# A change to a kernel

A Trainium2 kernel in Tile for eight cores. Each change is traced through the code before it is run; then its result is given, and at the end why.

## The inputs

From the reference program:

~~~python
D_MODEL = 1024
BATCH = 1
SEQ = 512
DEPTH = 2
GRID_W = 64
CTX_LEN = 256
HEAD_DIM = 64
BRANCH_W = 256
N_BRANCH = 4
A_Q_HEADS = 4
A_KV_HEADS = 2
D_Q_HEADS = 4
D_KV_HEADS = 2
FNET_GROUPS = 4
SGU_GROUPS = 4
GROUP_W = 64
CHUNK = 128
Q_BLOCK = 128
WINDOW = 128
ROPE_BASE = 10000.0
EPS = 1e-6
KV_W = 128
IN_SIZES = (BRANCH_W, KV_W, KV_W, BRANCH_W,
            BRANCH_W, KV_W, KV_W, BRANCH_W,
            BRANCH_W, BRANCH_W,
            BRANCH_W, BRANCH_W, BRANCH_W)
IN_W = 9 * BRANCH_W + 4 * KV_W
kernel_name = "hybrid_prefix_dit_block"
_drawn_inputs = setup_float32
def setup_float32(seed: int = 0) -> dict:
    key = jax.random.key(0)
    ks = jax.random.split(key, 24)
    f32 = jnp.float32
    nrm = lambda k, shape, s: jax.random.normal(k, shape, f32) * s
    return {
        'x': nrm(ks[0], (BATCH, SEQ, D_MODEL), 1.0),
        'c': nrm(ks[1], (BATCH, D_MODEL), 1.0),
        'ctx': nrm(ks[2], (BATCH, CTX_LEN, D_MODEL), 1.0),
        'c_ctx': nrm(ks[3], (D_MODEL,), 1.0),
        'norm_w': 1.0 + nrm(ks[4], (DEPTH, D_MODEL), 0.02),
        'w_ada': nrm(ks[5], (DEPTH, D_MODEL, 3 * D_MODEL), 0.5 * D_MODEL ** -0.5),
        'b_ada': nrm(ks[6], (DEPTH, 3 * D_MODEL), 0.02),
        'w_in': nrm(ks[7], (DEPTH, D_MODEL, IN_W), D_MODEL ** -0.5),
        'qn_a': 1.0 + nrm(ks[8], (DEPTH, HEAD_DIM), 0.02),
        'kn_a': 1.0 + nrm(ks[9], (DEPTH, HEAD_DIM), 0.02),
        'qn_d': 1.0 + nrm(ks[10], (DEPTH, HEAD_DIM), 0.02),
        'kn_d': 1.0 + nrm(ks[11], (DEPTH, HEAD_DIM), 0.02),
        'sink_d': nrm(ks[12], (DEPTH, D_Q_HEADS), 0.5),
        'w_fnet': nrm(ks[13], (DEPTH, FNET_GROUPS, GROUP_W, GROUP_W), GROUP_W ** -0.5),
        'w_sp': nrm(ks[14], (DEPTH, SGU_GROUPS, CHUNK, CHUNK), CHUNK ** -0.5),
        'b_sp': 1.0 + nrm(ks[15], (DEPTH, SGU_GROUPS, CHUNK), 0.02),
        'w_br': nrm(ks[16], (DEPTH, N_BRANCH, BRANCH_W, D_MODEL), BRANCH_W ** -0.5),
        'w_merge': nrm(ks[17], (DEPTH, D_MODEL, N_BRANCH * D_MODEL), D_MODEL ** -0.5),
        'b_merge': nrm(ks[18], (DEPTH, N_BRANCH * D_MODEL), 0.02),
        'w_out': nrm(ks[19], (DEPTH, D_MODEL, D_MODEL), D_MODEL ** -0.5),
    }
def setup_float32(seed=0):
    import zlib
    import numpy as np
    out = dict(_drawn_inputs(seed))
    spreads = {}
    factors = {'ctx': 5.779,
     'norm_w': 8.0,
     'b_ada': 3.632,
     'qn_a': 8.0,
     'kn_a': 8.0,
     'qn_d': 8.0,
     'kn_d': 8.0,
     'sink_d': 8.0,
     'b_sp': 8.0,
     'b_merge': 8.0}
    for name, (base, spread) in spreads.items():
        noise = np.random.default_rng([zlib.crc32(name.encode()), seed]).standard_normal(out[name].shape)
        drawn = base * np.exp(spread * noise) if base else spread * noise
        out[name] = jnp.asarray(drawn.astype(out[name].dtype))
    for name, factor in factors.items():
        out[name] = (out[name] * factor).astype(out[name].dtype)
    return out
def setup_inputs():
    return {k: jnp.asarray(v).astype(jnp.bfloat16) for k, v in setup_float32(0).items()}
~~~

## The kernel

This version passes the check below. Parts that the changes do not touch are left out, as marked.

~~~python
import numpy as np
import ml_dtypes
import concourse.bass as bass
from concourse import mybir
from contextlib import ExitStack
BF = mybir.dt.bfloat16
F16 = mybir.dt.float16
F32 = mybir.dt.float32
ACT = mybir.ActivationFunctionType
ALU = mybir.AluOpType
AX = mybir.AxisListType
GROUPS = [list(range(8))]
# ... lines 13 to 22 left out
def _tables():
# ... lines 24 to 31 left out
    tok = np.arange(512)
# ... lines 33 to 74 left out
def _body(tc, ins, outs, es):
    nc = tc.nc
    out = outs[0]
    mm = nc.tensor.matmul
    act = nc.scalar.activation
    V_ = nc.vector
    tabs = {k: nc.inline_tensor(np.ascontiguousarray(v), name="tab_" + k) for k, v in _tables().items()}
    SYNC = mybir.DependencyInfo(mybir.DependencyClass.Sync, mybir.DependencyReason.DATA)
    gate = [None]
    P = es.enter_context(tc.sbuf_pool(name="persist", bufs=1))
# ... lines 85 to 92 stand in the diff
            tc.add_manual_dep(i.ins, gate[0].ins.name, SYNC, reason="load behind an exchange")
        return i
    def load(name, shape, dt, src, eng=None):
        t = P.tile(shape, dt, name=name)
        ld(t[:], src, eng)
        return t
    def psbig():
# ... lines 100 to 109 stand in the diff
    crow = P.tile([16, 128], BF, name="crow")
    ld(crow[0:8, :], ins["c"][0].rearrange("(k p) -> k p", p=128), nc.scalar)
    ld(crow[8:16, :], ins["c_ctx"][:].rearrange("(k p) -> k p", p=128), nc.gpsimd)
    vecs = P.tile([22, 128], BF, name="vecs")
    ld(vecs[0:6, :], ins["b_ada"][:, :].rearrange("l (j p) -> (l j) p", p=128), nc.scalar)
    ld(vecs[6:22, :], ins["norm_w"][:, :].rearrange("l (j p) -> (l j) p", p=128), nc.scalar)
    nc.scalar.preload_act_table_set("natural_log_exp_and_others")
    eye_b = load("eye_b", [128, 128], BF, tabs["eye_b"][:, :])
# ... lines 118 to 153 left out
        for dst, off, n in parts[lo:hi]:
            ld(win[l][:, :, dst:dst + n], v[:, :, bass.ds(off, n)])
    load_win(0, 0, 2)
    eps = P.tile([128, 1], F32, name="eps")
# ... lines 158 to 164 left out
    blk = P.tile([128, 128], BF, name="blk")
# ... lines 166 to 169 left out
    modt = [P.tile([128, 24, 2], F32, name=f"mod{l}") for l in range(2)]
    Hx = P.tile([128, 8, 512], F16, name="Hx")
    Hc = P.tile([128, 8, 256], F16, name="Hc")
    H = (Hx, Hc)
# ... lines 174 to 178 left out
    PARTS = ((64, 0), (32, 1))
    cca = tc.collective(replica_groups=GROUPS, shared_outs=[modt[0][:]], sems=1, stream="a")
    cc = cca.__enter__()
    pc = pssm()
    mm(pc[:, 0:16], lhsT=crow[:], rhs=eye_b[0:16, 0:16], start=True, stop=True)
    th = W.tile([128, 16], F32, name="th")
    V_.tensor_scalar(out=th[:], in0=pc[:, 0:16], scalar1=-1.0, scalar2=80.0, op0=ALU.mult, op1=ALU.min)
    act(out=th[:], in_=th[:], func=ACT.Exp)
    V_.tensor_scalar(out=th[:], in0=th[:], scalar1=1.0, scalar2=None, op0=ALU.add)
# ... lines 188 to 194 stand in the diff
    mm(pv_[:, 0:22], lhsT=vecs[:], rhs=eye_b[0:22, 0:22], start=True, stop=True)
# ... lines 196 to 202 stand in the diff
    def mod_own(l):
        pm = pssm()
        for k in range(8):
            for j in range(3):
                mm(pm[:, 2 * j:2 * j + 2], lhsT=wada[l][:, k, 128 * j:128 * j + 128], rhs=scT[:, k::8],
                   start=(k == 0 and j == 0), stop=(k == 7), skip_group_check=True)
        mine = W.tile([128, 3, 2], F32, name="modmine")
        i = V_.tensor_add(mine[:], pm[:, 0:6].rearrange("p (j c) -> p j c", c=2), vt[:, 3 * l:3 * l + 3].unsqueeze(2).to_broadcast([128, 3, 2]))
        return mine, i
    def mod_send(cc, i, l, mine):
        bcast(cc, i, modt[l][:].rearrange("p (R j) c -> p R (j c)", R=8), mine[:].rearrange("p j c -> p (j c)"), repeat="R p f -> S p R f")(modt[l][:])
    def mod_cols(l):
        a = P.tile([128, 8, 2], F32, name=f"acol{l}")
        V_.scalar_tensor_tensor(out=a[:], in0=modt[l][:, 8:16, :], scalar=1.0, in1=vt[:, 6 + 8 * l:14 + 8 * l].unsqueeze(2).to_broadcast([128, 8, 2]),
                                op0=ALU.add, op1=ALU.mult)
        acol[l] = a
    class Norm:
        def __init__(self, T, j):
            self.T, self.j = T, j
            self.sq = W.tile([128, 8, T], BF, name=f"sq{j}")
            self.rs = W.tile([128, T], F32, name=f"rs{j}")
            self.xa = W.tile([128, 8, T], F32, name=f"xa{j}")
            self.h = W.tile([128, 8, T], F16, name=f"hown{j}")
        def square(self, x, half):
            s = slice(4 * half, 4 * half + 4)
# ... lines 228 to 234 stand in the diff
            act(out=self.rs[:], in_=self.ps[:, 0:self.T], func=ACT.Ln, bias=eps[:])
            act(out=self.rs[:], in_=self.rs[:], func=ACT.Exp, scale=-0.5)
        def scale(self, x, l, half):
            s = slice(4 * half, 4 * half + 4)
            nc.gpsimd.tensor_mul(self.xa[:, s, :], x[:, s, :], acol[l][:, s, self.j:self.j + 1].to_broadcast([128, 4, self.T]))
        def times(self, half, x=None):
            s = slice(4 * half, 4 * half + 4)
            V_.tensor_mul(self.xa[:, s, :], (self.xa if x is None else x)[:, s, :], self.rs[:].unsqueeze(1).to_broadcast([128, 4, self.T]))
# ... lines 243 to 246 left out
    xh = P.tile([128, 6, 1024], F16, name="xh")
# ... lines 248 to 250 left out
        V_.tensor_scalar(out=xh[:, m, :], in0=xtm[:, m, :], scalar1=ssq[:, m:m + 1], scalar2=None, op0=ALU.mult)
    act(out=junk_a[:], in_=xtm[:, 0, :], func=ACT.Square, accum_out=ssq[:, 0:1])
    mine, mi = mod_own(0)
    mod_send(cc, 0, 0, mine)
    def sumsq_v(m):
        V_.scalar_tensor_tensor(out=junk_v[:], in0=xtm[:, m, :], scalar=1.0, in1=xtm[:, m, :], op0=ALU.mult, op1=ALU.mult, accum_out=ssq[:, m:m + 1])
# ... lines 257 to 267 left out
    gate[0] = mi
# ... lines 269 to 274 left out
    ld(vec2[0:8, :], ins["b_merge"][:, :].rearrange("l (j p) -> (l j) p", p=128), nc.gpsimd)
    ld(vec2[8:10, 0:64], ins["qn_a"][:, :], nc.gpsimd)
    ld(vec2[8:10, 64:128], ins["kn_a"][:, :], nc.gpsimd)
    ld(vec2[10:12, 0:64], ins["qn_d"][:, :], nc.gpsimd)
    ld(vec2[10:12, 64:128], ins["kn_d"][:, :], nc.gpsimd)
    ld(vec2[12:14, :], ins["b_sp"][:, bass.ds(grp, 1), :].rearrange("l o p -> (l o) p"))
# ... lines 281 to 298 stand in the diff
    nc.gpsimd.memset(kT[64:128, :], 0.0)
    nc.gpsimd.memset(kT[96:97, :], 64.0)
    wmg = [None, None]
    def load_wmg(l):
        t = P.tile([128, 8, 512], BF, name=f"wmg{l}")
        v = ins["w_merge"][l].rearrange("(k p) f -> p k f", p=128)
        for h in range(4):
            ld(t[:, 2 * h:2 * h + 2, :], v[:, 2 * h:2 * h + 2, :])
        wmg[l] = t
    wbr = [None, None]
    wout = [None, None]
    def load_wbr(l):
        t = P.tile([128, 8, 1024], BF, name="wbr")
        v = ins["w_br"][l].rearrange("b w d -> (b w) d")
        ad = v[0:512, :].rearrange("(R j q) d -> j R q d", R=8, j=4, q=16)
        for j in range(4):
            ld(t[:, j, :], ad[j])
        for b in (2, 3):
            bc = v[256 * b:256 * b + 256, :].rearrange("(R j q) d -> j R q d", R=8, j=2, q=16)
# ... lines 318 to 331 stand in the diff
    ld(sk8[:], ins["sink_d"][:, :].rearrange("(o l) h -> o l h", o=1).to_broadcast([128, 2, 4]))
    xin = P.tile([96, 1024], BF, name="xin")
    load_wmg(0)
    ld(xin[0:64, :], ins["x"][0, bass.ds(pid * 64, 64), :])
    ld(xin[64:96, :], ins["ctx"][0, bass.ds(pid * 32, 32), :])
    load_wada(1, 4)
    wsp = P.tile([128, 2, 128], BF, name="wsp")
    ld(wsp[:], ins["w_sp"][:, bass.ds(grp, 1), :, :].rearrange("l o p q -> p (l o) q"))
    wfn = P.tile([64, 2, 32], BF, name="wfn")
    ld(wfn[:], ins["w_fnet"][:, bass.ds(grp, 1), :, bass.ds((pid % 2) * 32, 32)].rearrange("l o p q -> p (l o) q"))
    dftx = P.tile([128, 2, 4, 512], F16, name="dftx")
    dfv = tabs["dftx"][:, :].rearrange("p (a m n) -> p a m n", a=2, m=4)
    for a in range(2):
        for m in range(2):
            ld(dftx[:, a, 2 * m:2 * m + 2, :], dfv[:, a, 2 * m:2 * m + 2, :])
# ... lines 347 to 352 stand in the diff
    sinT = ctab[:, T_SIN:T_SIN + 512]
    cosw, rotw, wcol, skc, wspT, cw = [], [], [], [], [None, None], [None, None]
    hbm = P.tile([128, 8], F32, name="hbm")
    sel32 = P.tile([128, 8], F32, name="sel32")
    RAW = P.tile([128, 6, 193], BF, name="RAW")
    G_ = nc.gpsimd
# ... lines 359 to 364 stand in the diff
        V_.tensor_copy(vt[:, 22:36], pv2[:, 0:14])
        wc = P.tile([128, 2], F32, name="wcol")
        wt_ = W.tile([128, 2], F32, name="wtmp")
        V_.tensor_scalar(out=wc[:], in0=vt[:, 30:32], scalar1=sel32[:, 1:2], scalar2=sel32[:, 7:8], op0=ALU.mult, op1=ALU.mult)
        V_.tensor_scalar(out=wt_[:], in0=vt[:, 32:34], scalar1=sel32[:, 0:1], scalar2=sel32[:, 7:8], op0=ALU.mult, op1=ALU.mult)
        V_.tensor_add(wc[:], wc[:], wt_[:])
        for l in range(2):
            wcol.append(wc[:, l:l + 1])
# ... lines 373 to 387 left out
    def tables_mix(l, pw):
        mm(pw[:, 0:128], lhsT=wsp[:, l, :], rhs=eye_b[:], start=True, stop=True)
        mm(pw[:, 128:160], lhsT=ctab[0:64, T_DFC:T_DFC + 128], rhs=wfn[:, l, :], start=True, stop=True)
        wt = P.tile([128, 160], BF, name=f"wspT{l}")
        V_.tensor_copy(wt[:], pw[:, 0:160])
        wspT[l] = wt[:, 0:128]
        cw[l] = wt[:, 128:160]
    def htile(m, k):
        return Hx[:, k, 128 * m:128 * m + 128] if m < 4 else Hc[:, k, 128 * (m - 4):128 * (m - 4) + 128]
    def proj(dst, w, c0, j, ks=range(8)):
        for k in ks:
            mm(dst, lhsT=w[:, k, c0:c0 + 128], rhs=H[j][:, k, :], start=(k == 0), stop=(k == 7))
    YR = [None, None]
    GR = [None, None]
    class Gates:
        def __init__(self, l, j, cc, sem0):
            self.l, self.j, self.T = l, j, 64 if j == 0 else 32
            self.Gt = W.tile([128, 4, 8, self.T], BF, name=f"Gt{j}")
            self.cc, self.sem0 = cc, sem0
            self.gen = self._run()
            self.left = 32 if j == 0 else 32
        def _run(self):
# ... lines 410 to 429 stand in the diff
                    return
    class Merge:
        def __init__(self, l, j, Z):
            self.l, self.j, self.T, self.Z = l, j, 64 if j == 0 else 32, Z
        def y(self, c, ps, o0):
            l, j, T = self.l, self.j, self.T
            Y = YR[j]
            first = [o0 == 0, o0 == 0]
            def one(b, hh, lhsT, rhs, stop):
                o = 512 * (b % 2) + o0 + T * (2 * (b // 2) + hh)
                mm(ps[:, o:o + T], lhsT=lhsT, rhs=rhs, start=first[b % 2], stop=stop, skip_group_check=True)
                first[b % 2] = False
            for hh in range(2):
                d0 = 512 * hh + 128 * c
                for b in (2, 3):
                    for q in range(2):
                        one(b, hh, wbr[l][:, 2 * b + q, d0:d0 + 128], Y[:, 2 * b + q, :], q == 1)
            for hh in range(2):
                d0 = 512 * hh + 128 * c
                for q in range(4):
                    for b in range(2):
                        one(b, hh, wbr[l][64 * b:64 * b + 64, q, d0:d0 + 128], Y[64 * b:64 * b + 64, q, :], q == 3)
        def gate1(self, c):
# ... lines 453 to 459 stand in the diff
                act(out=ye[:].rearrange("p b s f -> p b (s f)"), in_=ps[:].rearrange("p (b f) -> p b f", b=2)[:, :, o0:o0 + 4 * T], func=ACT.Copy)
                V_.tensor_mul(pr[:], g, ye[:])
            else:
# ... lines 463 to 469 stand in the diff
            self.l, self.w = l, win[l]
            self.sq = W.tile([128, 768], BF, name="qsq")
            self.rq = W.tile([128, 768], F32, name="rq")
            self.qn = W.tile([128, 768], F16, name="qn")
# ... lines 474 to 476 left out
            self.mx = W.tile([128, 6], F32, name="mx")
            self.m16 = W.tile([128, 6], F16, name="m16")
            self.es = W.tile([128, 6], F32, name="es")
            self.den = W.tile([128, 6], F32, name="den")
            self.on = W.tile([128, 6, 64], F16, name="on")
            self.oc = W.tile([128, 6, 32], BF, name="oc")
            self.Gs = W.tile([128, 768], BF, name="Gs")
        def square(self, a, b):
            act(out=self.sq[:, a:b], in_=self.qk[:, a:b], func=ACT.Square)
        def sums(self, a, b):
            mm(self.ss[:, a:b], lhsT=blk[:], rhs=self.sq[:, a:b], start=True, stop=True)
        def rstd(self, a, b):
            act(out=self.rq[:, a:b], in_=self.ss[:, a:b], func=ACT.Ln, bias=eps[:])
            act(out=self.rq[:, a:b], in_=self.rq[:, a:b], func=ACT.Exp, scale=-0.5)
# ... lines 491 to 497 stand in the diff
            t2 = W.tile([128, 512], F16, name="t2")
            V_.tensor_mul(t1[:], self.qn[:, 0:512], cosw[self.l][:])
            V_.tensor_mul(t2[:], self.pr[:], sinT)
            V_.tensor_add(kT[0:64, 0:512], t1[64:128, :], t2[64:128, :])
            V_.tensor_add(qT[0:64, 0:512], t1[0:64, :], t2[0:64, :])
        def ctx_k(self):
# ... lines 504 to 520 stand in the diff
            lo = 0
            q = qT[:, 128 * i:128 * i + 128]
            if i < 4:
                mm(ps[:, 0:512], lhsT=q, rhs=kT[:, 0:512], start=True, stop=False)
                if i > 0:
                    mm(ps[:, 128 * (i - 1):128 * i], lhsT=eye_h[:], rhs=mask[:, 0:128], start=False, stop=(i == 3))
                if i < 3:
                    mm(ps[:, 128 * (i + 1):128 * (i + 2)], lhsT=eye_h[:], rhs=mask[:, 128:256], start=False, stop=True)
            else:
                lo = 512
            mm(ps[:, 512:768], lhsT=q, rhs=kT[:, 512:768], start=True, stop=True)
            V_.reduce_max(self.mx[:, i:i + 1], ps[:, lo:768], axis=AX.X)
        def smax_x(self, i):
            ps = psbig()
            q = qT[:, 128 * i:128 * i + 128]
            mm(ps[:, 0:512], lhsT=q, rhs=kT[:, 0:512], start=True, stop=False)
            if i > 0:
                mm(ps[:, 128 * (i - 1):128 * i], lhsT=eye_h[:], rhs=mask[:, 0:128], start=False, stop=(i == 3))
            if i < 3:
# ... lines 540 to 551 stand in the diff
            for i in range(lo, hi):
                o = 128 * (i - base)
                mm(pm[96:97, o:o + 128], lhsT=self.m16[:, i:i + 1], rhs=eye_h[:], start=True, stop=True, tile_position=(0, 96))
# ... lines 555 to 561 stand in the diff
            for m in range(n):
                for a in range(2):
                    mm(G[64 * a:64 * a + 64, 0:T], lhsT=RAW[:, m0 + m, 0:64], rhs=d[:, a, m, :], start=(m == 0), stop=(m == n - 1))
            return G
        def dft_out(self, G, j):
            a, b = ((0, 512), (512, 768))[j]
            act(out=self.Gs[:, a:b], in_=G[:, 0:b - a], func=ACT.Copy)
# ... lines 569 to 586 left out
        def sgu(self, ps, lo, hi):
            n = 32 * (hi - lo)
            mm(ps[:, 0:n].rearrange("p (m c) -> p m c", c=32), lhsT=wspT[self.l], rhs=self.UV[:, lo:hi, 0:32], start=True, stop=True)
            V_.scalar_tensor_tensor(out=self.oc[:, lo:hi, :], in0=ps[:, 0:n].rearrange("p (m c) -> p m c", c=32), scalar=vt[:, 34 + self.l:35 + self.l],
                                    in1=self.UV[:, lo:hi, 32:64], op0=ALU.add, op1=ALU.mult)
        def out_mix(self, O, lo, hi):
            n = 128 * (hi - lo)
            mm(O[64:96, 0:n], lhsT=cw[self.l], rhs=self.Gs[:, 128 * lo:128 * hi], start=True, stop=True, tile_position=(0, 64))
            for i in range(lo, hi):
                o = 128 * (i - lo)
                mm(O[96:128, o:o + 128], lhsT=self.oc[:, i, :], rhs=eye_b[:], start=True, stop=True, tile_position=(0, 96))
        def out_att(self, O, lo, hi):
            for i in range(lo, hi):
                o = 128 * (i - lo)
                mm(O[0:64, o:o + 128], lhsT=self.on[:, i, :], rhs=eye_b[:], start=True, stop=True)
        def y(self, O, Y, j):
            a, b = ((0, 512), (512, 768))[j]
# ... lines 604 to 646 stand in the diff
        if k == 0:
            sumsq_v(5)
# ... lines 649 to 722 stand in the diff
        for k in range(8):
            mm(px[:, T * k:T * k + T], lhsT=xin[64 * j:64 * j + T, 128 * k:128 * k + 128], rhs=eye_b[64 * j:64 * j + T, 64 * j:64 * j + T], start=True, stop=True)
        t = P.tile([128, 8, T], F32, name=f"xT{j}")
# ... lines 726 to 817 stand in the diff
    FO = P.tile([128, 8, 512], BF, name="FO")
# ... lines 819 to 902 stand in the diff
    ghi = W.tile([128, 8], BF, name="ghi")
    glo = W.tile([128, 8], BF, name="glo")
    V_.tensor_scalar(out=gcol[:], in0=modt[1][:, 16:24, 0], scalar1=0.25, scalar2=None, op0=ALU.mult)
    V_.tensor_copy(ghi[:], gcol[:])
    V_.tensor_sub(glo[:], gcol[:], ghi[:])
    for k in range(8):
        h, c = k // 4, k % 4
        mm(pt[64 * h:64 * h + 64, 128 * c:128 * c + 128], lhsT=x1[0][:, k, :], rhs=eye_f[:], start=True, stop=True)
        for n, gg in enumerate((ghi, glo)):
            mm(pt[64 * h:64 * h + 64, 512 + 128 * c:512 + 128 * c + 128], lhsT=gg[:, k:k + 1].to_broadcast([128, 64]), rhs=eye_b[:], start=(n == 0), stop=(n == 1))
    xtok = P.tile([128, 512], F32, name="xtok")
    act(out=xtok[:], in_=pt[:, 0:512], func=ACT.Copy)
# ... lines 915 to 938 stand in the diff
        for h in range(2):
            (nc.sync if h == 0 else nc.scalar).dma_start(out=ov[h, n], in_=FO[64 * h:64 * h + 64, :, 256 * n:256 * n + 256])
~~~

## The check

Each version is built for the chip and then run in the instruction-level simulator with its race detector on. The run must end, and the outputs must be finite and agree with the reference within bounds. A version can fail by a data race, a semaphore race, a deadlock, NaN or inf, wrong values, a read of memory that it has not written, or a refusal by the build. The simulator fills memory that was never written with NaN and refuses most reads of bytes that still belong to an earlier tile. Tile gives a tile its slot at its first write; tiles of one tag take their slots in the order in which the code first writes them, while other ready work may be reordered; a deadlock over slots is found when the kernel is built. The race detector takes semaphore waits and drains, with what follows from them, as order. Queue order serves between TensorE's matmuls and transposes, except in the row-tile case below; on another engine it does not order a compute instruction's write after an earlier compute instruction's read, whatever the distance. It also counts as data races, when nothing orders them, two engines on one PSUM bank and 32-partition quadrant, reads included; two matmuls from different row tiles of one tiling mode into one bank and quadrant; and two Pool instructions in which different Q7 cores both read or both write the same 16 partitions, the cores being counted from each operand's start partition. A wait on an engine's compute instruction covers its earlier compute instructions. Most reads of SBUF or PSUM bytes last written under another tensor's name are refused, padding included.

## Change 1, to the kernel above

~~~diff
--- before.py
+++ after.py
@@ -85,8 +85,7 @@
     W = es.enter_context(tc.sbuf_pool(name="work", bufs=1))
     big = es.enter_context(tc.psum_pool(name="big", bufs=2))
     smp = es.enter_context(tc.psum_pool(name="smp", bufs=2))
-    gtp = es.enter_context(tc.psum_pool(name="gtp", bufs=1))
-    accp = es.enter_context(tc.psum_pool(name="accp", bufs=1))
+    ga = es.enter_context(tc.psum_pool(name="ga", bufs=2))
     def ld(dst, src, eng=None):
         i = (eng or nc.sync).dma_start(out=dst, in_=src)
         if gate[0] is not None:
@@ -100,10 +99,8 @@
         return big.tile([128, 1024], F32, name="bigt")
     def pssm():
         return smp.tile([128, 512], F32, name="smt")
-    def psgt():
-        return gtp.tile([128, 512], F32, name="gtt")
-    def psacc():
-        return accp.tile([128, 512], F32, name="acct")
+    def psga():
+        return ga.tile([128, 512], F32, name="gat")
     def bcast(cc, i, o, a, **kw):
         inc = cc.remote_dma_broadcast_einops(o, a, remote_sem=cc.sems[i], **kw)
         return lambda *aps: cc.wait_inc(cc.sems[i], inc, acquire=list(aps))
@@ -188,7 +185,7 @@
     V_.reciprocal(th[:], th[:])
     scT = P.tile([128, 16], F16, name="scT")
     V_.tensor_mul(scT[:], th[:], pc[:, 0:16])
-    pw = psgt()
+    pw = psga()
     for _ in range(8):
         mm(pw[:], lhsT=warm[:, 0:128], rhs=warm[:], start=True, stop=True)
     pv_ = pssm()
@@ -196,7 +193,7 @@
     vt = P.tile([128, 36], F32, name="vt")
     V_.tensor_copy(vt[:, 0:22], pv_[:, 0:22])
     def keep_warm(n):
-        pw = psgt()
+        pw = psga()
         for _ in range(n):
             mm(pw[:], lhsT=warm[:, 0:128], rhs=warm[:], start=True, stop=True)
     acol = [None, None]
@@ -228,7 +225,7 @@
             act(out=self.sq[:, s, :], in_=x[:, s, :], func=ACT.Square)
         def sums(self, half):
             if half == 0:
-                self.ps = pssm()
+                self.ps = pssm() if self.j == 0 else psga()
             for k in range(4 * half, 4 * half + 4):
                 mm(self.ps[:, 0:self.T], lhsT=ones[:], rhs=self.sq[:, k, :], start=(k == 0), stop=(k == 7))
         def rstd(self):
@@ -281,18 +278,22 @@
     keep_warm(8)
     mod_cols(0)
     turn = [0]
-    def turned(m0, n, k):
-        i = turn[0]
-        turn[0] += 1
-        ps = (psacc, psgt, pssm, psbig)[i % 4]() if m0 == 0 else (psacc, psgt, pssm)[i % 3]()
-        T = 128 * n
-        for m in range(n):
-            mm(ps[:, 128 * m:128 * m + 128], lhsT=xh[:, m0 + m, 128 * k:128 * k + 128], rhs=eye_b[:], start=True, stop=True)
-        j = m0 // 4
-        if (i % 2 if j == 0 else i % 3 == 1):
-            act(out=H[j][:, k, :], in_=ps[:, 0:T], func=ACT.Identity, scale=acol[0][:, k, j:j + 1], bias=modt[0][:, k, j:j + 1])
+    def evac(j, k, src, on_act):
+        if on_act:
+            act(out=H[j][:, k, :], in_=src, func=ACT.Identity, scale=acol[0][:, k, j:j + 1], bias=modt[0][:, k, j:j + 1])
         else:
-            V_.tensor_scalar(out=H[j][:, k, :], in0=ps[:, 0:T], scalar1=acol[0][:, k, j:j + 1], scalar2=modt[0][:, k, j:j + 1], op0=ALU.mult, op1=ALU.add)
+            V_.tensor_scalar(out=H[j][:, k, :], in0=src, scalar1=acol[0][:, k, j:j + 1], scalar2=modt[0][:, k, j:j + 1], op0=ALU.mult, op1=ALU.add)
+    def turned_x(k):
+        ps = (psga, psga, pssm, psbig)[k % 4]()
+        for m in range(4):
+            mm(ps[:, 128 * m:128 * m + 128], lhsT=xh[:, m, 128 * k:128 * k + 128], rhs=eye_b[:], start=True, stop=True)
+        evac(0, k, ps[:, 0:512], k % 2)
+    def turned_c(k):
+        ps = psga()
+        for i in range(2):
+            for m in range(2):
+                mm(ps[:, 256 * i + 128 * m:256 * i + 128 * m + 128], lhsT=xh[:, 4 + m, 128 * (k + i):128 * (k + i) + 128], rhs=eye_b[:], start=True, stop=True)
+        return lambda i: evac(1, k + i, ps[:, 256 * i:256 * i + 256], i)
     qT = P.tile([128, 768], F16, name="qT")
     kT = P.tile([128, 768], F16, name="kT")
     nc.gpsimd.memset(qT[64:128, :], 0.0)
@@ -318,14 +319,15 @@
             for j in range(2):
                 ld(t[:, 2 * b + j, :], bc[j])
         wbr[l] = t
-    def load_wout(l, split=None):
+    def load_wout(l, n=8):
         t = P.tile([128, 8, 1024], BF, name="wout")
         v = ins["w_out"][l].rearrange("(k p) f -> p k f", p=128)
-        for h in range(8):
-            if h == 4 and split is not None:
-                split()
-            ld(t[:, h, :], v[:, h, :])
         wout[l] = t
+        def part(lo, hi):
+            for h in range(lo, hi):
+                ld(t[:, h, :], v[:, h, :])
+        part(0, n)
+        return lambda: part(n, 8)
     ld(qT[64:68, :], tabs["qfar"][bass.ds(pid * 4, 4), :])
     ld(kT[64:68, :], tabs["kfar"][:, :])
     sk8 = P.tile([128, 2, 4], BF, name="sk8")
@@ -347,6 +349,7 @@
     dftc = P.tile([128, 2, 2, 256], F16, name="dftc")
     ld(dftc[:], tabs["dftc"][:, :].rearrange("p (a m n) -> p a m n", a=2, m=2))
     load_wbr(0)
+    wout_rest = load_wout(0, 4)
     gate[0] = None
     sel = ctab[:, T_SEL:T_SEL + 8]
     mask = ctab[:, T_MASK:T_MASK + 256]
@@ -359,6 +362,7 @@
     G_.memset(RAW[:, :, 192:193], 1.0)
     G_.tensor_copy(eye_h[:], eye_b[:])
     G_.tensor_copy(sel32[:], sel)
+    g0 = []
     def tables_qk():
         pv2 = pssm()
         mm(pv2[:, 0:14], lhsT=vec2[:], rhs=eye_b[0:14, 0:14], start=True, stop=True)
@@ -410,20 +414,18 @@
             l, j, T = self.l, self.j, self.T
             for c in range(4):
                 if j == 0:
-                    ps = psgt() if c % 2 == 0 or self.spare is None else self.spare()
+                    ps = psga()
                     dst = ps[:]
                 else:
-                    if c % 2 == 0:
-                        ps = psgt()
-                    dst = ps[:, 256 * (c % 2):256 * (c % 2) + 256]
+                    ps = psga()
+                    dst = ps[:, 0:256]
                 for k in range(8):
                     mm(dst, lhsT=wmg[l][:, k, 128 * c:128 * c + 128], rhs=H[j][:, k, :], start=(k == 0), stop=(k == 7))
                     if k < 7:
                         yield
-                act(out=self.Gt[:, c], in_=dst.rearrange("p (s t) -> p s t", s=8), func=ACT.Tanh, scale=0.5, bias=hbm[:, 4 * l + c:4 * l + c + 1])
+                self.last = act(out=self.Gt[:, c], in_=dst.rearrange("p (s t) -> p s t", s=8), func=ACT.Tanh, scale=0.5, bias=hbm[:, 4 * l + c:4 * l + c + 1])
                 bcast(self.cc, self.sem0 + c, GR[j][:, c], self.Gt[:, c], rearrange="R p S f -> S p R f")(GR[j][:, c])
                 yield
-        spare = None
         def fill(self, n):
             for _ in range(n):
                 if next(self.gen, "end") == "end":
@@ -453,7 +455,7 @@
             V_.tensor_scalar(out=GR[self.j][:, c], in0=GR[self.j][:, c], scalar1=1.0, scalar2=None, op0=ALU.add)
         def gatemul(self, c, ps, o0, through=False):
             T, j = self.T, self.j
-            pr = W.tile([128, 2, 2, 2 * T], BF, name=f"prod{j}{c % 2}")
+            pr = W.tile([128, 2, 2, 2 * T], BF, name=f"prod{j}{c}")
             g = GR[j][:, c].rearrange("p (s b h) t -> p b s (h t)", s=2, b=2)
             if through:
                 ye = W.tile([128, 2, 2, 2 * T], F16, name=f"ye{c % 2}")
@@ -463,7 +465,10 @@
                 for b in range(2):
                     o = 512 * b + o0
                     V_.tensor_mul(pr[:, b], g[:, b], ps[:, o:o + 4 * T].rearrange("p (s f) -> p s f", s=2))
+            return pr
+        def add1(self, pr):
             V_.tensor_add(pr[:, 0], pr[:, 0], pr[:, 1])
+        def add2(self, c, pr):
             V_.tensor_add(self.Z[:, c].rearrange("p h t -> p (h t)"), pr[:, 0, 0], pr[:, 0, 1])
     class Layer:
         def __init__(self, l):
@@ -491,7 +496,7 @@
         def normed(self, a, b):
             V_.tensor_mul(self.qn[:, a:b], self.qk[:, a:b], self.rq[:, a:b])
         def rot(self):
-            self.pr = self.rotp()
+            self.pr = psga()
             mm(self.pr[:], lhsT=rotw[self.l][:], rhs=self.qn[:, 0:512], start=True, stop=True)
         def rope(self):
             t1 = W.tile([128, 512], F16, name="t1")
@@ -504,17 +509,23 @@
             V_.tensor_scalar(out=kT[0:64, 512:768], in0=self.qn[64:128, 512:768], scalar1=wcol[self.l][64:128, :], scalar2=None, op0=ALU.mult)
         def ctx_q(self):
             V_.tensor_scalar(out=qT[0:64, 512:768], in0=self.qn[0:64, 512:768], scalar1=wcol[self.l][0:64, :], scalar2=None, op0=ALU.mult)
-        def tok(self, g, c0=0, c1=192):
+        def tok(self, g, c0=0, c1=192, between=None):
             ps = pssm()
             n = c1 - c0
             for m2 in range(2):
+                if m2 == 1 and between is not None:
+                    between()
                 for k in range(8):
                     mm(ps[:, 192 * m2:192 * m2 + n], lhsT=htile(2 * g + m2, k), rhs=self.w[:, k, 256 + c0:256 + c1], start=(k == 0), stop=(k == 7))
             act(out=RAW[:, 2 * g:2 * g + 2, c0:c1], in_=ps[:, 0:384].rearrange("p (m c) -> p m c", m=2)[:, :, 0:n], func=ACT.Copy)
         def gelu(self, a, b):
             act(out=self.UV[:, a:b, :], in_=RAW[:, a:b, 64:128], func=ACT.Gelu)
         def silu(self, ps, a, b):
+            self.silu_a(ps, a, b)
+            self.silu_v(ps, a, b)
+        def silu_a(self, ps, a, b):
             act(out=self.zt[:, a:b], in_=ps, func=ACT.Tanh, scale=0.5)
+        def silu_v(self, ps, a, b):
             V_.scalar_tensor_tensor(out=self.zs[:, a:b], in0=self.zt[:, a:b], scalar=1.0, in1=ps, op0=ALU.add, op1=ALU.mult)
         def smax(self, i):
             ps = psbig()
@@ -540,12 +551,13 @@
                 mm(ps[:, 128 * (i + 1):128 * (i + 2)], lhsT=eye_h[:], rhs=mask[:, 128:256], start=False, stop=True)
             V_.reduce_max(self.mx[:, i:i + 1], ps[:, 0:512], axis=AX.X)
         def smax_c(self):
-            ps = psbig()
-            for i in range(4):
-                mm(ps[:, 256 * i:256 * i + 256], lhsT=qT[:, 128 * i:128 * i + 128], rhs=kT[:, 512:768], start=True, stop=True)
             mc = W.tile([128, 4], F32, name="mxc")
-            V_.reduce_max(mc[:].unsqueeze(2), ps[:].rearrange("p (i c) -> p i c", i=4), axis=AX.X)
-            V_.tensor_tensor(out=self.mx[:, 0:4], in0=self.mx[:, 0:4], in1=mc[:], op=ALU.max)
+            for g in range(2):
+                ps = psbig()
+                for i in range(2):
+                    mm(ps[:, 256 * i:256 * i + 256], lhsT=qT[:, 256 * g + 128 * i:256 * g + 128 * i + 128], rhs=kT[:, 512:768], start=True, stop=True)
+                V_.reduce_max(mc[:, 2 * g:2 * g + 2].unsqueeze(2), ps[:, 0:512].rearrange("p (i c) -> p i c", i=2), axis=AX.X)
+                V_.tensor_tensor(out=self.mx[:, 2 * g:2 * g + 2], in0=self.mx[:, 2 * g:2 * g + 2], in1=mc[:, 2 * g:2 * g + 2], op=ALU.max)
         def maxcol(self, lo, hi):
             V_.tensor_scalar(out=self.m16[:, lo:hi], in0=self.mx[:, lo:hi], scalar1=skc[self.l][:], scalar2=-1.0 / 64, op0=ALU.max, op1=ALU.mult)
         def maxmove(self, pm, lo, hi, base):
@@ -555,7 +567,7 @@
         def maxrow(self, pm, lo, hi, base):
             V_.tensor_copy(qT[96:97, 128 * lo:128 * hi], pm[96:97, 128 * (lo - base):128 * (hi - base)])
         def sinkexp(self, lo, hi):
-            act(out=self.es[:, lo:hi], in_=self.m16[:, lo:hi], func=ACT.Exp, scale=64.0, bias=skc[self.l][:])
+            return act(out=self.es[:, lo:hi], in_=self.m16[:, lo:hi], func=ACT.Exp, scale=64.0, bias=skc[self.l][:])
         def dft(self, j):
             G = psbig()
             T, n, m0, d = (512, 4, 0, dftx) if j == 0 else (256, 2, 4, dftc)
@@ -604,43 +616,42 @@
             return V_.tensor_mul(Y[:], O[:, 0:b - a].rearrange("p (s t) -> p s t", s=8), self.zs[:, a:b].rearrange("p (s t) -> p s t", s=8))
     def send_y(cc, i, Y, j):
         bcast(cc, i, YR[j][:], Y[:], rearrange="R (j q) S t -> S (R q) j t", sizes={"q": 16})(YR[j][:])
-    def weigh_x(L, gx, fills, G, O_first):
+    def weigh_x(L, gx, fills, G, hooks={}):
         L.PT = W.tile([128, 6, 512], BF, name="PT")
-        L.acc = psacc()
         order = (4, 5, 0, 1, 2, 3)
         for n, j in enumerate(order):
             L.st(j)
             if n == 1:
                 L.dft_out(G, 0)
+                L.acc = psga()
             if n == 2:
                 L.sgu(G, 0, 4)
             if n > 0:
                 L.pv(n == 1, order[n - 1], False)
-            if n > 1:
-                gx.fill(fills)
+            gx.fill(fills[n])
             if n == 4:
                 O = psbig()
                 L.out_mix(O, 0, 4)
-        gx.fill(1)
+            if n in hooks:
+                hooks[n]()
+        gx.fill(fills[6])
         L.pv(False, 3, True)
         L.weigh(L.acc, 0, 4)
-        gx.fill(3)
+        gx.fill(fills[7])
         L.out_att(O, 0, 4)
         Yx = W.tile([128, 8, 64], BF, name="Yx")
-        yi = L.y(O, Yx, 0)
-        return Yx, yi
+        return Yx, L.y(O, Yx, 0)
     for j, T in ((0, 64), (1, 32)):
         YR[j] = P.tile([128, 8, T], BF, name=f"YR{j}")
         GR[j] = P.tile([128, 4, 8, T], BF, name=f"GR{j}")
     ccb = tc.collective(replica_groups=GROUPS, shared_outs=[YR[0][:], GR[0][:], modt[1][:]], sems=6, stream="b")
     cc = ccb.__enter__()
     L = Layer(0)
-    L.rotp = psacc
     gx = Gates(0, 0, cc, 1)
     L.qk = psbig()
     z = pssm()
     for k in range(4):
-        turned(0, 4, k)
+        turned_x(k)
     for k in range(8):
         proj(L.qk[:, 0:512], L.w, 0, 0, (k,))
         proj(z[:], L.w, 128, 0, (k,))
@@ -649,74 +660,86 @@
         if k == 1:
             act(out=junk_a[:], in_=xtm[:, 4, :], func=ACT.Square, accum_out=ssq[:, 4:5])
         if k < 4:
-            turned(0, 4, k + 4)
+            turned_x(k + 4)
         if k == 1:
             rstd_tok(4)
     scale_tok(4)
     scale_tok(5)
+    L.square(0, 512)
+    e0 = turned_c(0)
+    e2 = turned_c(2)
+    e0(0)
+    e0(1)
+    L.ss = psbig()
+    L.sums(0, 512)
+    L.rstd(0, 512)
     tables_qk()
     tables_rope(0, G_)
-    turn[0] = 0
-    L.square(0, 512)
-    for k in range(3):
-        turned(4, 2, k)
-    L.ss = psbig()
-    L.sums(0, 512)
-    for k in range(8):
-        proj(L.qk[:, 512:768], L.w, 0, 1, (k,))
-        if k < 5:
-            turned(4, 2, k + 3)
-        if k == 2:
-            L.rstd(0, 512)
-        if k == 3:
-            L.normed(0, 512)
-    L.square(512, 768)
-    V_.tensor_scalar(out=hbm[:], in0=vt[:, 22:30], scalar1=0.5, scalar2=None, op0=ALU.mult)
+    for T, j in PARTS:
+        g = P.tile([128, 8, T], F32, name=f"g0{j}")
+        G_.tensor_scalar(out=g[:], in0=modt[0][:, 16:24, j:j + 1].to_broadcast([128, 8, T]), scalar1=0.25, scalar2=None, op0=ALU.mult)
+        g0.append(g)
+    e2(0)
+    e2(1)
+    def proj_c(*ks):
+        proj(L.qk[:, 512:768], L.w, 0, 1, ks)
+    def between():
+        proj_c(0, 1)
+        e4 = turned_c(4)
+        proj_c(2, 3)
+        e6 = turned_c(6)
+        e4(0)
+        L.normed(0, 512)
+        e4(1)
+        e6(0)
+        e6(1)
+        proj_c(4, 5)
+    L.tok(0, between=between)
     L.rot()
     L.rope()
-    L.tok(0)
-    L.sums(512, 768)
+    proj_c(6, 7)
+    L.square(512, 768)
+    L.tok(1, between=lambda: L.sums(512, 768))
     L.rstd(512, 768)
     L.normed(512, 768)
+    V_.tensor_scalar(out=hbm[:], in0=vt[:, 22:30], scalar1=0.5, scalar2=None, op0=ALU.mult)
     L.ctx_k()
     L.ctx_q()
     tables_sink()
-    L.tok(1)
-    gx.fill(3)
     L.smax(0)
+    L.tok(2)
+    L.smax(1)
     gx.fill(2)
-    L.smax(1)
-    L.tok(2)
     L.gelu(0, 6)
-    L.silu(z[:], 0, 512)
+    L.silu_a(z[:], 0, 512)
     L.smax(2)
     gx.fill(2)
     L.smax(3)
-    G = L.dft(0)
+    gx.fill(2)
     pm = pssm()
     L.maxcol(0, 3)
     L.maxmove(pm, 0, 3, 0)
     L.maxrow(pm, 0, 3, 0)
+    G = L.dft(0)
     L.maxcol(3, 4)
     L.maxmove(pm, 3, 4, 0)
     L.maxrow(pm, 3, 4, 0)
-    L.sinkexp(0, 4)
-    tables_mix(0, psacc())
-    gx.fill(4)
-    Yx, yi = weigh_x(L, gx, 1, G, None)
+    si = L.sinkexp(0, 4)
+    L.silu_v(z[:], 0, 512)
+    tables_mix(0, psga())
+    gate[0] = si
+    wout_rest()
+    gate[0] = None
+    mods = []
+    Yx, yi = weigh_x(L, gx, (1, 1, 1, 1, 1, 1, 2, 4), G, {3: lambda: mods.append(mod_own(1)[0])})
     send_y(cc, 0, Yx, 0)
-    gate[0] = mi
-    def behind():
-        gate[0] = yi
-    load_wout(0, behind)
+    mod_send(cc, 5, 1, mods[0])
+    gx.fill(99)
+    gate[0] = gx.last
     load_win(1, 0, 9)
     eye_f = load("eye_f", [128, 128], F32, tabs["eye_f"][:, :])
     load_wmg(1)
     gate[0] = None
-    gx.spare = pssm
-    gx.fill(99)
-    mine, _ = mod_own(1)
-    mod_send(cc, 5, 1, mine)
     xT = []
     for T, j in PARTS:
         px = psbig()
@@ -726,92 +749,102 @@
         act(out=t[:], in_=px[:, 0:8 * T].rearrange("p (k t) -> p k t", t=T), func=ACT.Copy)
         xT.append(t)
     ccb.__exit__(None, None, None)
-    g0 = []
-    for T, j in PARTS:
-        g = P.tile([128, 8, T], F32, name=f"g0{j}")
-        G_.tensor_scalar(out=g[:], in0=modt[0][:, 16:24, j:j + 1].to_broadcast([128, 8, T]), scalar1=0.25, scalar2=None, op0=ALU.mult)
-        g0.append(g)
-    def out_x(Z, wo, po):
+    mod_cols(1)
+    def out_x(Z, wo, po, cs):
         T = Z.shape[-1]
+        for c in cs:
+            if c < 3:
+                for hh in range(2):
+                    for d in range(8):
+                        mm(po[:, T * d:T * d + T], lhsT=wo[:, 4 * hh + c, 128 * d:128 * d + 128], rhs=Z[:, c, hh, :], start=(c == 0 and hh == 0 and d == 0), stop=False, skip_group_check=True)
+            else:
+                for d in range(8):
+                    for hh in range(2):
+                        mm(po[:, T * d:T * d + T], lhsT=wo[:, 4 * hh + 3, 128 * d:128 * d + 128], rhs=Z[:, 3, hh, :], start=False, stop=(hh == 1), skip_group_check=True)
+    def merge_x(l, Z, outp):
+        mg = Merge(l, 0, Z)
+        prs = []
         for c in range(3):
-            for hh in range(2):
-                for d in range(8):
-                    mm(po[:, T * d:T * d + T], lhsT=wo[:, 4 * hh + c, 128 * d:128 * d + 128], rhs=Z[:, c, hh, :], start=(c == 0 and hh == 0 and d == 0), stop=False, skip_group_check=True)
-        for d in range(8):
-            for hh in range(2):
-                mm(po[:, T * d:T * d + T], lhsT=wo[:, 4 * hh + 3, 128 * d:128 * d + 128], rhs=Z[:, 3, hh, :], start=False, stop=(hh == 1), skip_group_check=True)
-    def merge_x(l, Z):
-        mg = Merge(l, 0, Z)
+            mg.gate1(c)
         for c in range(4):
-            mg.gate1(c)
             ps = psbig()
             mg.y(c, ps, 0)
-            mg.gatemul(c, ps, 0, c < 3)
+            if c == 3:
+                mg.gate1(3)
+            prs.append(mg.gatemul(c, ps, 0, c < 3))
+            if c > 0:
+                mg.add1(prs[c - 1])
+                mg.add2(c - 1, prs[c - 1])
+            if c > 1:
+                outp(c - 2)
+        mg.add1(prs[3])
+        mg.add2(3, prs[3])
+        outp(2)
+        outp(3)
     Zx = W.tile([128, 4, 2, 64], BF, name="Zx")
-    merge_x(0, Zx)
+    po = psga()
+    merge_x(0, Zx, lambda c: out_x(Zx, wout[0], po, (c,)))
     nc.scalar.preload_act_table_set("natural_log_exp_and_others")
-    mod_cols(1)
-    po = psacc()
-    out_x(Zx, wout[0], po)
     x1 = [P.tile([128, 8, T], F32, name=f"x1{j}") for T, j in PARTS]
-    def update(nn, po, half):
+    def update(nn, po):
         T, j = nn.T, nn.j
-        s = slice(4 * half, 4 * half + 4)
-        V_.tensor_mul(x1[j][:, s, :], po[:, 4 * T * half:4 * T * half + 4 * T].rearrange("p (c t) -> p c t", t=T), g0[j][:, s, :])
-        V_.tensor_add(x1[j][:, s, :], x1[j][:, s, :], xT[j][:, s, :])
-        nn.square(x1[j], half)
-        nn.scale(x1[j], 1, half)
+        s = [slice(4 * h, 4 * h + 4) for h in range(2)]
+        for h in range(2):
+            V_.tensor_mul(x1[j][:, s[h], :], po[:, 4 * T * h:4 * T * h + 4 * T].rearrange("p (c t) -> p c t", t=T), g0[j][:, s[h], :])
+        for h in range(2):
+            V_.tensor_add(x1[j][:, s[h], :], x1[j][:, s[h], :], xT[j][:, s[h], :])
+            nn.square(x1[j], h)
+            nn.scale(x1[j], 1, h)
     nx, nctx = Norm(64, 0), Norm(32, 1)
     ccx = tc.collective(replica_groups=GROUPS, shared_outs=[Hx[:], YR[1][:], GR[1][:]], sems=7, stream="c")
     cc = ccx.__enter__()
     gc = Gates(0, 1, cc, 3)
+    update(nx, po)
     zc = pssm()
     proj(zc[:, 0:256], L.w, 128, 1)
-    update(nx, po, 0)
-    update(nx, po, 1)
-    gc.fill(7)
+    gc.fill(6)
     nx.sums(0)
     nx.sums(1)
     L.smax(4)
     L.smax(5)
     nx.rstd()
+    L.maxcol(4, 6)
     nx.times(0)
     nx.times(1)
     nx.shift(1, 0)
     send_hx(cc, 0, nx.h, 0)
     nx.shift(1, 1)
     send_hx(cc, 1, nx.h, 1)
-    L.maxcol(4, 6)
     pm = pssm()
     L.maxmove(pm, 4, 6, 4)
     L.maxrow(pm, 4, 6, 4)
+    G = L.dft(1)
+    L.silu_a(zc[:, 0:256], 512, 768)
+    L.silu_v(zc[:, 0:256], 512, 768)
     L.sinkexp(4, 6)
-    gc.fill(1)
-    L.silu(zc[:, 0:256], 512, 768)
-    G = L.dft(1)
-    L.dft_out(G, 1)
-    L.sgu(G[:, 512:], 4, 6)
-    gc.fill(4)
+    gc.fill(2)
     ps = pssm()
     for j in (4, 5):
         mm(ps[:, 256 * (j - 4):256 * (j - 4) + 256], lhsT=kT[:, 128 * j:128 * j + 128], rhs=qT[:, 512:768], start=True, stop=True)
     PC = W.tile([128, 512], BF, name="PC")
     act(out=PC[:], in_=ps[:], func=ACT.Exp)
-    gc.fill(6)
-    acc = psacc()
+    L.dft_out(G, 1)
+    L.sgu(G[:, 512:], 4, 6)
+    gc.fill(8)
+    acc = psga()
     for j in (4, 5):
         for i in range(2):
             mm(acc[:, 65 * i:65 * i + 65], lhsT=PC[:, 256 * (j - 4) + 128 * i:256 * (j - 4) + 128 * i + 128], rhs=RAW[:, j, 128:193], start=(j == 4 and i == 0), stop=(j == 5), skip_group_check=True)
     L.weigh(acc, 4, 6)
     O = psbig()
     L.out_mix(O, 4, 6)
-    gc.fill(6)
+    gc.fill(8)
     L.out_att(O, 4, 6)
     Yc = W.tile([128, 8, 32], BF, name="Yc")
     L.y(O, Yc, 1)
     send_y(cc, 2, Yc, 1)
     gc.fill(99)
-    tables_mix(1, psacc())
+    tables_mix(1, psga())
     ccx.__exit__(None, None, None)
     tables_rope(1, G_)
     G_.memset(qT[96:97, 0:512], 0.0)
@@ -819,84 +852,78 @@
     ccf = tc.collective(replica_groups=GROUPS, shared_outs=[Hc[:], YR[0][:], GR[0][:], FO[:]], sems=8, stream="f")
     cc = ccf.__enter__()
     L = Layer(1)
-    L.rotp = pssm
     gx = Gates(1, 0, cc, 1)
     nc.scalar.preload_act_table_set("natural_log_exp_and_others")
-    L.qk = psacc()
+    L.qk = psga()
     z = pssm()
-    for ks in (range(0, 4), range(4, 8)):
-        proj(L.qk[:, 0:512], L.w, 0, 0, ks)
-        proj(z[:], L.w, 128, 0, ks)
-    L.square(0, 512)
     Zc = W.tile([128, 4, 2, 32], BF, name="Zc")
     mg = Merge(0, 1, Zc)
-    def ctx_cols(g):
+    proj(L.qk[:, 0:512], L.w, 0, 0, range(0, 4))
+    proj(z[:], L.w, 128, 0, range(0, 4))
+    prs = []
+    for c in range(4):
+        mg.gate1(c)
+    for g in range(2):
         ps = psbig()
         for c in (2 * g, 2 * g + 1):
-            mg.gate1(c)
             mg.y(c, ps, 128 * (c % 2))
-            mg.gatemul(c, ps, 128 * (c % 2))
-    L.tok(0)
-    L.ss = psgt()
+            prs.append(mg.gatemul(c, ps, 128 * (c % 2)))
+        for c in (2 * g, 2 * g + 1):
+            mg.add1(prs[c])
+        for c in (2 * g, 2 * g + 1):
+            mg.add2(c, prs[c])
+    proj(L.qk[:, 0:512], L.w, 0, 0, range(4, 8))
+    proj(z[:], L.w, 128, 0, range(4, 8))
+    L.square(0, 512)
+    po = psga()
+    out_x(Zc, wout[0], po, range(4))
+    L.ss = psbig()
     L.sums(0, 512)
     L.rstd(0, 512)
-    ctx_cols(0)
+    update(nctx, po)
     L.normed(0, 512)
-    ctx_cols(1)
-    L.tok(1)
-    po = psacc()
-    out_x(Zc, wout[0], po)
-    L.rot()
-    update(nctx, po, 0)
-    update(nctx, po, 1)
-    gx.fill(4)
-    nctx.sums(0)
-    nctx.sums(1)
+    L.tok(0, between=lambda: (nctx.sums(0), nctx.sums(1)))
     nctx.rstd()
-    L.rope()
     for half in range(2):
         nctx.times(half)
+    for half in range(2):
         last = nctx.shift(1, half)
     send_hc(cc, 0, nctx.h)
     gate[0] = last
     load_wbr(1)
     load_wout(1)
     gate[0] = None
+    L.rot()
+    L.rope()
+    L.tok(1)
     gx.fill(3)
-    L.smax_x(0)
-    L.smax_x(1)
+    for i in range(4):
+        L.smax_x(i)
+        gx.fill(1)
+    kp = psbig()
+    for k in range(8):
+        mm(kp[:, 0:256], lhsT=L.w[:, k, 0:128], rhs=Hc[:, k, :], start=(k == 0), stop=(k == 7))
+    act(out=L.sq[:, 512:768], in_=kp[:, 0:256], func=ACT.Square)
+    L.tok(2, 128, 192, between=lambda: mm(kp[:, 512:768], lhsT=blk[:], rhs=L.sq[:, 512:768], start=True, stop=True))
+    act(out=L.rq[:, 512:768], in_=kp[:, 512:768], func=ACT.Ln, bias=eps[:])
+    act(out=L.rq[:, 512:768], in_=L.rq[:, 512:768], func=ACT.Exp, scale=-0.5)
+    V_.tensor_mul(L.qn[:, 512:768], kp[:, 0:256], L.rq[:, 512:768])
+    L.ctx_k()
     gx.fill(1)
-    gx.fill(2)
-    L.smax_x(2)
-    L.smax_x(3)
-    gx.fill(5)
-    nc.scalar.preload_act_table_set("natural_log_exp_and_others")
-    L.qk = L.ss = psbig()
-    def ctx_keys(qk):
-        for k in range(8):
-            mm(qk[:, 0:256], lhsT=L.w[:, k, 0:128], rhs=Hc[:, k, :], start=(k == 0), stop=(k == 7))
-        act(out=L.sq[:, 512:768], in_=qk[:, 0:256], func=ACT.Square)
-        gx.fill(1)
-        mm(qk[:, 512:768], lhsT=blk[:], rhs=L.sq[:, 512:768], start=True, stop=True)
-        act(out=L.rq[:, 512:768], in_=qk[:, 512:768], func=ACT.Ln, bias=eps[:])
-        act(out=L.rq[:, 512:768], in_=L.rq[:, 512:768], func=ACT.Exp, scale=-0.5)
-        V_.tensor_mul(L.qn[:, 512:768], qk[:, 0:256], L.rq[:, 512:768])
-    ctx_keys(L.qk)
-    L.ctx_k()
-    L.tok(2, 128, 192)
+    L.gelu(0, 4)
+    L.silu_a(z[:], 0, 512)
     L.smax_c()
     G = L.dft(0)
-    L.gelu(0, 4)
-    L.silu(z[:], 0, 512)
+    gx.fill(2)
     L.maxcol(0, 4)
     pm = pssm()
     L.maxmove(pm, 0, 4, 0)
     L.maxrow(pm, 0, 4, 0)
     L.sinkexp(0, 4)
+    L.silu_v(z[:], 0, 512)
     gx.fill(2)
-    Yx, yi = weigh_x(L, gx, 2, G, None)
+    Yx, yi = weigh_x(L, gx, (1, 1, 2, 2, 2, 2, 2, 4), G)
     send_y(cc, 5, Yx, 0)
-    gx.spare = pssm
     gx.fill(99)
     pt = psbig()
     gcol = W.tile([128, 8], F32, name="gcol")
@@ -915,24 +942,21 @@
     gtok = P.tile([128, 512], F32, name="gtok")
     act(out=gtok[:], in_=pt[:, 512:1024], func=ACT.Copy)
     Zx = W.tile([128, 4, 2, 64], BF, name="Zx")
-    merge_x(1, Zx)
-    po = psacc()
+    po = psga()
     fo = W.tile([128, 512], F32, name="fo")
     fb = [W.tile([128, 256], BF, name=f"fb{n}") for n in range(2)]
-    def out_tok(c, n):
-        for hh in range(2):
-            for h in range(2):
-                mm(po[64 * h:64 * h + 64, 256 * n:256 * n + 256], lhsT=Zx[:, c, hh, :], rhs=wout[1][:, 4 * hh + c, 512 * h + 256 * n:512 * h + 256 * n + 256],
-                   start=(c == 0 and hh == 0 and n == 0), stop=(c == 3 and hh == 1), skip_group_check=True)
-    for c in range(3):
+    def out_tok(c):
         for n in range(2):
-            out_tok(c, n)
-    for n in range(2):
-        out_tok(3, n)
-        s = slice(256 * n, 256 * n + 256)
-        V_.tensor_mul(fo[:, s], po[:, s], gtok[:, s])
-        V_.tensor_add(fb[n][:], fo[:, s], xtok[:, s])
-        bcast(cc, 6 + n, FO[:, :, s], fb[n][:], repeat="R p f -> S p R f")(FO[:, :, s])
+            for hh in range(2):
+                for h in range(2):
+                    mm(po[64 * h:64 * h + 64, 256 * n:256 * n + 256], lhsT=Zx[:, c, hh, :], rhs=wout[1][:, 4 * hh + c, 512 * h + 256 * n:512 * h + 256 * n + 256],
+                       start=(c == 0 and hh == 0 and n == 0), stop=(c == 3 and hh == 1), skip_group_check=True)
+            if c == 3:
+                s = slice(256 * n, 256 * n + 256)
+                V_.tensor_mul(fo[:, s], po[:, s], gtok[:, s])
+                V_.tensor_add(fb[n][:], fo[:, s], xtok[:, s])
+                bcast(cc, 6 + n, FO[:, :, s], fb[n][:], repeat="R p f -> S p R f")(FO[:, :, s])
+    merge_x(1, Zx, out_tok)
     ccf.__exit__(None, None, None)
     ov = out[0].rearrange("(r t) (h n d) -> h n t r d", r=8, h=2, n=2)
     for n in range(2):
~~~

### Trace

**Step 1. The diff, in order.**
- Pools: `gtp` (1 bank) and `accp` (1 bank) become `ga`, bufs=2, tag `gat`; helper `psga`.
- `pw`, `keep_warm`: now `psga`. `Norm.sums`: `psga` for j=1.
- `turned` splits into `turned_x` (4 token tiles), `turned_c` (two k per bank) and `evac`.
- `load_wout(l, n)` returns a closure for the rest; first four parts load early.
- `Gates._run`: one `psga` per c; `self.last` kept; `spare` gone.
- `gatemul`: tag `prod{j}{c}`, with the adds in `add1` and `add2`.
- `rot`: `psga`. `tok`: `between` callback. `silu` split. `smax_c` in two halves. `sinkexp` returns its instruction.
- `weigh_x`: fill list, hooks, `acc` from `psga`.
- Layer 0, merge, context part, layer 1 and the final projection are reordered; `g0`, `mod_own(1)`, `mod_send` and `mod_cols(1)` move.

**Step 2. PSUM total.** `big` is 2 x 2 banks, `smp` 2, `ga` 2: eight banks, as before. The Trainium skill's PSUM page gives eight 2 KiB banks per partition, so this is exactly full.

**Step 3. `turned_x` slots.** For k=0..3 the tiles are ga, ga, smp, big. `L.qk` (big) and `z` (smp) are first written after k=3. Then k=4 and 5 take the ga slots that `evac(0, 0)` and `evac(0, 1)` free, k=6 the smp slot that z does not hold, and k=7 the big slot of k=3. Each release depends only on an evacuation issued earlier. No cycle.

**Step 4. `turned_c`.** `e0` and `e2` write 512 columns each: k at 0:256, k+1 at 256:512. Four closed groups share a bank; a later `start=True` clears bits, not data, and no earlier group accumulates again. Evacuation alternates Vector (i=0) and Scalar (i=1) on one bank; Tile serialises same-bank pairs. In `between`, `e4` needs e0's slot and `e6` needs e2's; `e0(0)` to `e2(1)` are all issued earlier. `proj_c(4, 5)` follows `e4(0)`, `e4(1)`; `proj_c(6, 7)` follows `e6(1)`. Context k=0..7 are all written before use.

**Step 5. Does interleaving inside `tok(0)` break accumulation?** The context group is `L.qk[:, 512:768]`, the second bank of its tile, and opens with `start=(k == 0)`. Until k=7 only `proj_c` writes that bank; `tok` writes an smp bank. `tok` at m2=1 starts at column 192 after m2=0 has finished. Sums stay intact.

**Step 6. Big slots around it.** `qk` and `ss` hold both. The next `psbig` is `smax(0)`, after `rstd(512, 768)` and `normed(512, 768)`, the last readers. `L.sums(512, 768)` inside `tok(1)` has its `square` in front of it. Closed.

**Step 7. Moved tables.** `tables_qk` writes `vt[:, 22:36]` before `hbm` reads `vt[:, 22:30]`, and `hbm` precedes the first Tanh. `tables_rope(0, G_)` precedes `rot`. `g0` reads `modt[0]`, which `mod_cols(0)` already consumed, and `G_` is bound before it. The bodies of `tables_rope` and `tables_sink` are left out.

**Step 8. ga in layer 0's attention.** `pr` is released by `rope`. Each gate c takes eight fills. Three `fill(2)` give six steps, so gate c=0 holds one slot; `tables_mix(0, psga())` takes and frees the other. In `weigh_x`, n=0 gives step 7. At n=1 `acc` is first written by `pv`, then the fill reaches 8 and the Tanh frees c=0. At n=2 c=1 takes that slot. Through n=5 the count is 12, then 14; `weigh` frees `acc`; 18 follows, with c=2 starting at 17. Never a third live ga tile.

**Step 9. Layer 1's count.** 3 + 4 + 1 = 8, so c=0 closes before `smax_c`. Then 10, 12; n=0 13, n=1 14, n=2 16 (c=1 closes beside `acc`), n=3 18, n=5 22, then 24 and 28. Again two at most. Earlier `qk` and `po` hold ga; `update(nctx, po)` and `normed` release them before `nctx.sums` and `rot` ask.

**Step 10. Context gates.** `po` is read by `update(nx, po)` before `gc.fill(6)`. Then 6 + 2 closes c=0, 8 closes c=1, `acc` opens and `weigh` closes it, 8 closes c=2. smp holds `zc` plus `nx.ps`, then `zc` plus `pm`; `silu_v` frees zc before `ps`. No wait on a later instruction.

**Step 11. `merge_x`.** c=2 calls `outp(0)` after `add2(0)` at c=1; c=3 calls `outp(1)`; the tail adds `add2(3)`, then `outp(2)`, `outp(3)`. In `out_x` the single start is c=0, hh=0, d=0; the other d find cleared bits and overwrite, later passes add. In `out_tok` the starts lie on partition halves 0:64 and 64:128, separate quadrants. At c=3, n=0 is complete before Vector reads it; Tile orders n=1 behind that read. `prod` tiles are distinct, so `prs[c - 1]` survives the next gatemul.

**Step 12. Layer 0's context merge, in layer 1's section.** `y` at offset 0 starts the bank; offset 128 relies on cleared bits. `add2` fills all four Zc columns before `out_x`. `kp` uses bank 0 for keys and bank 1 for sums; the last reader precedes `smax_c`, whose two halves use one `psbig` each. The dropped `preload_act_table_set` is no gap: the Trainium skill's activation page says a pass inserts needed loads.

**Step 13. Loads and exchanges.** The `wout` tile is filled by `part(0, 4)` and, behind `si`, `part(4, 8)`, all before `out_x`. `load_wout(1)` comes after the last read of `wout[0]`. `gx.last` is set before it gates. Indices remain 0..5, 0..6 and 0..7 for sems=6, 7 and 8, each used once. `mod_send` waits on `modt[1]`; `mod_cols(1)` follows the exit. Every core sends in one order.

**Step 14. Space.** New SBUF is two more `prod0` at 1,024 B and two more `prod1` at 512 B: 3,072 B per partition. Nothing is freed. Several large tiles (`xtm`, `win`, `wada`) are allocated in left-out lines, so a total cannot be formed. This remains a residual risk.

**Step 15. Weighing.** No certain fault appears. The riskiest access is gate c=1 claiming a ga slot while `acc` is open; the fill at n=1, which issues c=0's Tanh, closes it. The forecast is a pass, with the build's space and slot checks the likeliest place to be wrong.

Verdict before the run: it passes the check (chance of passing: 75 in 100).

### Result

The version passed the check.

## Why change 1 passed

A near version deadlocked:

~~~text
concourse.bass_interp.DeadlockException: Deadlock detected!
Tile smt_1369 (needed by I-1370, InstMatmult from kernel.py::230) is waiting for a slot of tag 'smt' (without tag= or offset=, a tile's tag is its name) of pool 'smp' (bufs=2); all of that tag's slots are held by smt_1141, smt_1360.
If the tiles on a line above must be live at the same time, raise bufs= for their tag or give some of them another tag.
Core 0, ins I-1371, InstMatmult from kernel.py::230 deadlocked waiting for instruction I-1370, InstMatmult from kernel.py::230 to start in instruction I-1371
[cut]
~~~

From that version to this one:

~~~diff
--- before.py
+++ after.py
@@ -226,5 +226,5 @@
         def sums(self, half):
             if half == 0:
-                self.ps = pssm()
+                self.ps = pssm() if self.j == 0 else psga()
             for k in range(4 * half, 4 * half + 4):
                 mm(self.ps[:, 0:self.T], lhsT=ones[:], rhs=self.sq[:, k, :], start=(k == 0), stop=(k == 7))
~~~

The easiest place to break is `L.tok(0, between=lambda: (nctx.sums(0), nctx.sums(1)))` in layer 1. `tok` opens its own `pssm()` tile, and the callback runs between its `m2` = 0 and `m2` = 1 matmuls, before the Scalar copy that releases the tile. `z` holds the other smp slot until `L.silu_v(z[:], 0, 512)`, far below. Both slots of `smp` (bufs=2) are therefore taken when `nctx.sums(0)` asks for a tile.

The line `self.ps = pssm() if self.j == 0 else psga()` keeps this right: `nctx` has j = 1 and takes a ga slot. `update(nctx, po)` and `L.normed(0, 512)` are the last readers of the two ga tiles and come earlier.

The near version differs only in that line. Its message has `smt_1369` waiting on `smp` (bufs=2), held by `smt_1141` and `smt_1360`; by the printed code these are `z` and `tok`'s tile, since both are written by then, neither has had its last read, and line 230 is the matmul in `sums`. The gap from 1360 to 1369 fits `tok`'s eight `m2` = 0 matmuls. `tok`'s release needs matmuls that come after the blocked ones. The passing kernel also had `self.ps = pssm()`, but called `nctx.sums` after `L.tok(1)` had returned, not inside a `tok`. The rule, a slot per tag taken at first write in code order, comes from the check and the message. The near version got no program, so nothing reached a chip.

The trace in hindsight. The forecast was right. Step 9 came nearest: it names `update(nctx, po)` and `normed` as the releases before `nctx.sums`, which recounts correctly. No step counted smp inside layer 1's `tok(0)`: `z` plus `tok`'s tile is two of two. Step 15 therefore ranks "gate c=1 claiming a ga slot while `acc` is open" as the riskiest place, while the near version broke at smp. Step 13 is false in "`mod_send` waits on `modt[1]`": `wait_inc` only declares the count, and the later read in `mod_cols(1)` waits. The fill counts (8, 18, 28) and the 3,072 B of step 14 recount correctly. The pass settles step 14's space doubt and step 7's left-out `tables_rope` and `tables_sink` for the check. Step 12 on table loads is not settled for the chip.

To carry over. When a change runs a callback between the writes of an unfinished PSUM tile, count every live tile of each tag the callback allocates, including that unfinished tile and any tile whose last reader stands far below.
